# A change to a kernel

A Trainium2 kernel in raw Bass. Each change is traced through the code before it is run; then its result is given, and at the end why.

## The inputs

From the reference program:

~~~python
D_MODEL = 1024
BATCH = 1
SEQ = 256
DEPTH = 1
DEC_BATCH = 8
DEC_SEQ = 1
PAST_LEN = 2048
PAGE_SIZE = 128
POOL_WIDTH = D_MODEL // 2
POOL_GROUPS = 4
POOL_GROUP_DIM = POOL_WIDTH // POOL_GROUPS
POOL_WINDOWS = (2, 4, 8, 16)
POOL_HIST = max(POOL_WINDOWS) - 1
MLSTM_WIDTH = D_MODEL - POOL_WIDTH
MLSTM_HEADS = 4
HEAD_DIM = MLSTM_WIDTH // MLSTM_HEADS
CHUNK = 128
MIX_WIDTH = POOL_WIDTH + MLSTM_WIDTH
IN_COLS = POOL_WIDTH + 4 * MLSTM_WIDTH + 2 * MLSTM_HEADS
N_EXPERTS = 32
TOP_K = 4
D_FF = D_MODEL
SWIGLU_ALPHA = 1.702
SWIGLU_LIMIT = 7.0
MOE_BLOCK = 128
PLE_DIM = 256
DN_ALPHA = (2 * DEPTH) ** 0.25
DN_BETA = (8 * DEPTH) ** -0.25
LN_EPS = 1e-5
F32 = jnp.float32
kernel_name = 'hybrid_pool_mlstm_moe_deepnorm_step'
_drawn_inputs = setup_inputs
def setup_inputs(seed: int = 0) -> dict:
    key = jax.random.key(seed)
    ks = jax.random.split(key, 27)
    def nrm(k, shape, s):
        return s * jax.random.normal(k, shape, F32)
    H, dh = MLSTM_HEADS, HEAD_DIM
    return {
        'x_prompt': nrm(ks[0], (BATCH, SEQ, D_MODEL), 1.0),
        'x_sample': nrm(ks[1], (DEC_BATCH, DEC_SEQ, D_MODEL), 1.0),
        'state_pool': nrm(ks[2], (DEPTH, DEC_BATCH, POOL_HIST, POOL_WIDTH), 1.0),
        'state_mlstm_C': nrm(ks[3], (DEPTH, DEC_BATCH, H, dh, dh), 0.1),
        'state_mlstm_n': nrm(ks[4], (DEPTH, DEC_BATCH, H, dh), 0.1),
        'state_mlstm_m': nrm(ks[5], (DEPTH, DEC_BATCH, H), 0.5),
        'p_prompt': nrm(ks[6], (DEPTH, BATCH, SEQ, PLE_DIM), 1.0),
        'p_sample': nrm(ks[7], (DEPTH, DEC_BATCH, DEC_SEQ, PLE_DIM), 1.0),
        'w_in': nrm(ks[8], (DEPTH, D_MODEL, IN_COLS), D_MODEL ** -0.5),
        'b_i': nrm(ks[9], (DEPTH, H), 0.1),
        'b_f': jax.random.uniform(ks[10], (DEPTH, H), F32, 3.0, 6.0),
        'w_pool': nrm(ks[11], (DEPTH, POOL_GROUPS, POOL_GROUP_DIM, POOL_GROUP_DIM), POOL_GROUP_DIM ** -0.5),
        'pool_scale': 1.0 + nrm(ks[12], (DEPTH, POOL_WIDTH), 0.1),
        'mh_g': 1.0 + nrm(ks[13], (DEPTH, MLSTM_WIDTH), 0.1),
        'w_out': nrm(ks[14], (DEPTH, MIX_WIDTH, D_MODEL), DN_BETA * MIX_WIDTH ** -0.5),
        'ln1_g': 1.0 + nrm(ks[15], (DEPTH, D_MODEL), 0.1),
        'ln1_b': nrm(ks[16], (DEPTH, D_MODEL), 0.02),
        'w_router': nrm(ks[17], (DEPTH, D_MODEL, N_EXPERTS), D_MODEL ** -0.5),
        'b_router': nrm(ks[18], (DEPTH, N_EXPERTS), 0.01),
        'w_mlp1': nrm(ks[19], (DEPTH, N_EXPERTS, D_MODEL, 2 * D_FF), D_MODEL ** -0.5),
        'b_mlp1': nrm(ks[20], (DEPTH, N_EXPERTS, 2 * D_FF), 0.02),
        'w_mlp2': nrm(ks[21], (DEPTH, N_EXPERTS, D_FF, D_MODEL), DN_BETA * D_FF ** -0.5),
        'b_mlp2': nrm(ks[22], (DEPTH, N_EXPERTS, D_MODEL), 0.02),
        'ln2_g': 1.0 + nrm(ks[23], (DEPTH, D_MODEL), 0.1),
        'ln2_b': nrm(ks[24], (DEPTH, D_MODEL), 0.02),
        'w_ple': nrm(ks[25], (DEPTH, PLE_DIM, D_MODEL), DN_BETA * PLE_DIM ** -0.5),
        'w_ple_gate': nrm(ks[26], (DEPTH, D_MODEL, D_MODEL), D_MODEL ** -0.5),
    }
def setup_inputs(seed=0):
    import zlib
    import numpy as np
    out = dict(_drawn_inputs(seed))
    spreads = {}
    factors = {'b_router': 3.347, 'b_mlp1': 8.0, 'b_mlp2': 6.29, 'ln2_b': 2.974}
    for name, (base, spread) in spreads.items():
        noise = np.random.default_rng([zlib.crc32(name.encode()), seed]).standard_normal(out[name].shape)
        drawn = base * np.exp(spread * noise) if base else spread * noise
        out[name] = __import__('jax').numpy.asarray(drawn.astype(out[name].dtype))
    for name, factor in factors.items():
        out[name] = (out[name] * factor).astype(out[name].dtype)
    return out
~~~

## The kernel

This version passes the check below. Parts that the changes do not touch are left out, as marked.

~~~python
from contextlib import ExitStack
import numpy as np
import concourse.bass as bass
from concourse import mybir
F32 = mybir.dt.float32
BF16 = mybir.dt.bfloat16
I32 = mybir.dt.int32
U32 = mybir.dt.uint32
ALU = mybir.AluOpType
ACT = mybir.ActivationFunctionType
AX = mybir.AxisListType
P = 128
D = 1024
KD = D // P
SEQ = 256
SAMPLES = 8
TOK = SEQ + SAMPLES
CHUNKS = [(0, P), (P, P), (SEQ, SAMPLES)]
HEADS = 4
HD = 128
HIST = 15
WINDOWS = (2, 4, 8, 16)
STATES = SAMPLES * HEADS
EXPERTS = 32
TOPK = 4
FF = 1024
PLE = 256
# ... lines 28 to 33 stand in the diff
EPS = 1e-5
LIMIT = 7.0
SIG = 1.702
SLOTS = 16
SLOT = 2048
UNITS = 12
FIRST = 4
# ... lines 41 to 46 stand in the diff
C_HIST = C_EXP + EXPERTS
C_CNT = C_HIST + 4 * SAMPLES
C_RANK = C_CNT + 4 * 16
C_HALF = C_RANK + 3 * TOPK
# ... lines 51 to 56 left out
C_END = C_KIND + 2
# ... lines 58 to 70 left out
    for c, (t0, _) in enumerate(CHUNKS):
# ... lines 72 to 82 left out
def build(nc, consts, x_prompt, x_sample, state_pool, state_C, state_n, state_m, p_prompt, p_sample,
# ... lines 84 to 87 left out
    with ExitStack() as ctx:
        def sb(name, shape, dt=F32):
            return ctx.enter_context(nc.sbuf_tensor(name, shape, dt))
        sems = {}
        def sem(name):
            if name not in sems:
                sems[name] = ctx.enter_context(nc.semaphore(name))
            return sems[name]
        ctx.enter_context(nc.allow_non_contiguous_dma(reason="gate columns and small states"))
        ring = sb("ring", [P, SLOTS, SLOT])
        cst = sb("cst", [P, C_END])
# ... lines 99 to 104 left out
        wpool = sb("wpool", [P, 4, P])
        hist_mix = sb("hist_mix", [P, D])
# ... lines 107 to 110 left out
        srow = sb("srow", [STATES, 7, HD])
        scol = sb("scol", [P, 4, STATES])
        stat = sb("stat", [P, 64])
        bank = [ctx.enter_context(nc.psum_tensor(f"bank{b}", [P, 512], F32)) for b in range(8)]
        ident = cst[:, C_ID:C_ID + P]
        ones = cst[:, C_ONES:C_ONES + P]
        eps = cst[:, C_EPS:C_EPS + 1]
        xtok = xreg[:, :].rearrange("p (c d) -> p c d", c=3)
# ... lines 119 to 129 left out
        ROW_G, ROW_EMT, ROW_WK, ROW_SC = 0, 2, 4, 6
# ... lines 131 to 137 stand in the diff
        nout = small[0:HEADS, 36:37]
# ... lines 139 to 151 left out
        s_col = [stat[0:STATES, 2 + i:3 + i] for i in range(14)]
        (S_M0, S_LF, S_INTER, S_M, S_NM, S_DW, S_SC, S_EMT, S_QK, S_NQ, S_DEN, S_R, S_T, S_RSTD) = range(14)
# ... lines 154 to 162 left out
        scq = sb("scq", [P, STATES])[:, :]
# ... lines 164 to 173 stand in the diff
        qb = slots(12, 2, STATES * HD).rearrange("p (s k) -> p s k", s=STATES)
# ... lines 175 to 178 left out
        def part(n):
            off[0] += n
            return moe[:, off[0] - n:off[0]]
        info = part(6).rearrange("p (c v) -> p c v", c=3)
# ... lines 183 to 192 left out
        val_table = part(6 * TABLE).rearrange("p (c n v) -> p c n v", c=3, v=2)
# ... lines 194 to 211 stand in the diff
        x1T = xT
        q_row = nc.dram_tensor("q_row", (STATES, HD), F32).ap()
        k_row = nc.dram_tensor("k_row", (STATES, HD), F32).ap()
        ff_rows = nc.dram_tensor("ff_rows", (TOK * TOPK * 2, 512), F32).ap()
# ... lines 216 to 226 left out
        def unit_place(slot, u):
# ... lines 228 to 233 stand in the diff
            s = slot_of(body_unit)
            return sum(slot_of(v) == s for v in range(body_unit + 1))
        before = [2 if s < 4 else 1 if s < 10 else 0 for s in range(SLOTS)]
        @block.sync
        def _(sp):
            for c, (t0, n) in enumerate(CHUNKS):
                src = x_prompt[0, t0:t0 + n, :] if c < 2 else x_sample[:, 0, :]
                sp.dma_start(xtok[0:n, c, :], src).then_inc(sem(f"x_in{c}"), 16)
# ... lines 242 to 251 left out
            for g in range(3):
                rows_ = slice(g * EXPERTS, (g + 1) * EXPERTS)
                sp.dma_start(bsrc[rows_, 0:2 * FF], b_mlp1[0]).then_inc(sem("bias_in"), 16)
# ... lines 255 to 261 stand in the diff
# ... lines 262 to 265 left out
# ... lines 266 to 272 stand in the diff
            sp.dma_start(k_row, srow[:, SK, :]).then_inc(sem("qk_row"), 16)
            sp.wait_ge(sem("qk_row"), 32)
            sp.wait_ge(sem("bias_cast"), 3)
            sp.dma_start(kb, k_row.partition_broadcast(P)).then_inc(sem("kb_in"), 16)
# ... lines 277 to 279 left out
            for n in range(UNITS * STEP):
                s = slot_of(n)
                if n < UNITS:
                    if s < 10:
                        sp.wait_ge(sem("tile_ps"), 4 * (s // 2) + 4)
                    if s == 8:
                        sp.wait_ge(sem("mem_ps"), 2)
                        for c in range(2):
                            sp.dma_start(xtok[:, c, :], x_prompt[0, c * P:(c + 1) * P, :]).then_inc(sem("x_again"), 16)
# ... lines 289 to 306 left out
            npass = sp.value_load(extra[0:1, 0:1], min_val=0, max_val=PASSES - 1) + 1
# ... lines 308 to 312 left out
# ... lines 313 to 339 stand in the diff
        def _(pe):
# ... lines 341 to 356 left out
            last.then_inc(sem("gates_ps"), 1)
# ... lines 358 to 411 left out
            pe.matmul(bank[5][0:HEADS, 0:SEQ], ident[0:2 * HEADS, HEADS:2 * HEADS], gates[:, 0:SEQ],
# ... lines 413 to 419 stand in the diff
            pe.wait_ge(sem("rows_ready"), 1)
            for q in range(7):
                pe.transpose(bank[7][:, 4 * q:4 * q + 4], rows[:, q, :], ident[0:HEADS, 0:HEADS])
# ... lines 423 to 429 stand in the diff
# ... lines 430 to 432 left out
                pe.transpose(bank[6][0:STATES, i * HD:(i + 1) * HD], scol[:, i, :], ident).then_inc(sem("srow_ps"), 1)
# ... lines 434 to 445 left out
            for c in range(2):
# ... lines 447 to 453 stand in the diff
# ... lines 454 to 536 left out
            pe.transpose(bank[7][0:STATES, 0:P], scq, ident).then_inc(sem("scq_ps"), 1)
# ... lines 538 to 541 left out
            for h in range(HEADS):
                pe.transpose(bank[4][:, h * P:(h + 1) * P], CT[:, h, :], ident)
# ... lines 544 to 550 stand in the diff
                w = ring[:, k // 2, :].rearrange("p (k n) -> p k n", k=2)
# ... lines 552 to 566 left out
            for a in range(3):
                m = CHUNKS[a][1]
# ... lines 569 to 581 stand in the diff
# ... lines 582 to 587 left out
                for k in range(KD):
# ... lines 589 to 591 left out
# ... lines 592 to 598 stand in the diff
                gather()
                pe.wait_ge(sem("act_ready"), n + 1)
# ... lines 601 to 606 stand in the diff
                    pe.matmul(bank[4][BLOCK * h:BLOCK * (h + 1), :], sel[:, j % 2, :],
                              bias_parts[:, 2 * FF + 512 * h:2 * FF + 512 * h + 512], start=True, stop=False)
                for k in range(8):
# ... lines 610 to 618 left out
                    if k % 2 == 1:
# ... lines 620 to 625 stand in the diff
                for j in range(STEP):
# ... lines 627 to 655 stand in the diff
                    for k in range(4):
                        kk = 4 * half + k
# ... lines 658 to 672 stand in the diff
            counts = {}
            def step(ins, name="dve_chain"):
                counts[name] = counts.get(name, 0) + 1
                ins.then_inc(sem(name), 1)
                dve.wait_ge(sem(name), counts[name])
            TT = dve.tensor_tensor
            TS = dve.tensor_scalar
# ... lines 680 to 702 left out
            step(TT(s_spread.rearrange("g (b h) -> g b h", h=HEADS),
# ... lines 704 to 710 stand in the diff
# ... lines 711 to 731 left out
            step(STT(s_col[S_T], f_, -1.0, f_, ALU.mult, ALU.min), "soft_ready")
# ... lines 733 to 739 stand in the diff
# ... lines 740 to 781 left out
            step(TS(srow[:, SPROD, :], srow[:, SK, :], s_col[S_DW], None, ALU.mult))
# ... lines 783 to 789 stand in the diff
# ... lines 790 to 798 left out
            dve.engine_nop().then_inc(sem("vtok_done"), 1)
# ... lines 800 to 828 left out
            def mix_heads(c):
                dve.wait_ge(sem("hT_ps"), c + 1)
                dve.wait_ge(sem("tile_act"), 12)
                for h in range(HEADS):
                    ins = STT(mixT[:, 4 + h, c * P:(c + 1) * P], bank[6][:, h * P:(h + 1) * P], mhg[:, h:h + 1],
                              proj[:, T_O + h, c * P:(c + 1) * P], ALU.mult, ALU.mult)
                ins.then_inc(sem("hT_done"), 1)
# ... lines 836 to 847 left out
            step(TT(CT, CT, dec_b.unsqueeze(2).to_broadcast([P, HEADS, P]), ALU.mult))
# ... lines 849 to 855 stand in the diff
            step(STT(s_col[S_T], s_col[S_DEN], -1.0, s_col[S_DEN], ALU.mult, ALU.max))
# ... lines 857 to 861 left out
# ... lines 862 to 868 stand in the diff
                          proj[:, T_O + h, SEQ:TOK], ALU.mult, ALU.mult)
            ins.then_inc(sem("shT_done"), 1)
            def layer_norm(i, c, n, name):
                x = xtok[0:n, c, :]
                halves = [slice(0, 512), slice(512, 1024)]
                dve.wait_ge(sem("dve_chain"), counts["dve_chain"])
                step(dve.bn_aggr(ln_mv[0:n, :], ln_bn[0:n, :]), name + "_mv")
                for s in halves:
                    more(STT(x[:, s], x[:, s], ln_mv[0:n, 0:1], lnreg[0:n, s], ALU.subtract, ALU.mult))
                dve.wait_ge(sem(name + "_rstd"), i + 1)
                step(dve.reciprocal(ln_rstd[0:n, :], ln_rstd[0:n, :]))
                for h, s in enumerate(halves):
                    more(STT(x[:, s], x[:, s], ln_rstd[0:n, :], lnreg[0:n, D + 512 * h:D + 512 * h + 512],
                             ALU.mult, ALU.add), name + "_ready")
            def half_stats(n, half, x):
                more(dve.bn_stats(ln_bn[0:n, 6 * half:6 * half + 6], x))
# ... lines 885 to 941 left out
            def one_hot(n, parity):
                TT(onehot, cst[:, C_SLOT:C_SLOT + P].unsqueeze(1).to_broadcast([P, 3, P]),
                   pos_table[:, :, bass.ds(n, 1)].to_broadcast([P, 3, P]), ALU.is_equal).then_inc(sem("onehot_ready"), 1)
                dve.tensor_copy(info, val_table[:, :, bass.ds(n, 1), :].rearrange("p c o v -> p c (o v)"))\
# ... lines 946 to 957 stand in the diff
# ... lines 958 to 960 left out
                for q in range(2):
                    TS(glu[:, q, :], hb[q][:, 0, :], LIMIT, None, ALU.min).then_inc(sem("glu_ready"), 1)
                for q in range(2):
                    TS(lin[:, q, :], hb[q][:, 1, :], LIMIT, -LIMIT, ALU.min, ALU.max).then_inc(sem("lin_ready"), 1)
                dve.wait_ge(sem("lin_ready"), (n + 1) * 2)
                dve.wait_ge(sem("glu_ready"), (n + 1) * 2)
                STT(lin, lin, 1.0, glu, ALU.add, ALU.mult).then_inc(sem("h_read"), 1)
# ... lines 968 to 975 stand in the diff
            step(dve.tensor_reduce(gsum[:, 0:1], bank[4][:, 0:EXPERTS], AX.X, ALU.max))
            step(TS(gate4, cst[:, C_LIM:C_LIM + 4], gsum[:, 0:1], None, ALU.is_lt))
# ... lines 978 to 983 stand in the diff
# ... lines 984 to 986 left out
            for c, (t0, n) in enumerate(CHUNKS):
                dve.wait_ge(sem("pT_ps"), c + 1)
# ... lines 989 to 1015 stand in the diff
# ... lines 1016 to 1021 left out
            for g in (1, 3, 5):
                c = g // 2
                t0, n = CHUNKS[c]
# ... lines 1025 to 1027 left out
            act.wait_ge(sem("gates_ps"), 1)
            act.wait_ge(sem("gate_in"), 48)
            act.activation(gates[:, :], bank[6][0:2 * HEADS, 0:TOK], ACT.Identity, bias=gbias).then_inc(sem("gates_done"), 1)
            act.dma_start(srow[:, SN, :], state_n[0].rearrange("b h k -> (b h) k")).then_inc(sem("states_in"), 16)
            act.dma_start(s_col[S_M0], state_m.rearrange("o b h -> (b h) o")).then_inc(sem("states_in"), 16)
# ... lines 1033 to 1111 left out
            act.copy(urow[:, :], bank[7][0:HIST + SAMPLES, :]).then_inc(sem("cfin_done"), 1)
# ... lines 1113 to 1121 left out
            act.copy(ncol_out[:, :], bank[3][0:HEADS, 0:P]).then_inc(sem("cfin_done"), 1)
            act.copy(Cfin, bank[4][:, :].rearrange("p (h d) -> p h d", h=HEADS)).then_inc(sem("cfin_done"), 1)
            act.wait_ge(sem("s_mv_ready"), 1)
            root(s_col[S_RSTD], s_mv[:, 1:2], "h_rstd")
            def ln_root(i, c, name):
                n = CHUNKS[c][1]
                act.wait_ge(sem(name + "_mv"), i + 1)
# ... lines 1129 to 1136 stand in the diff
                             bank[6 + half][:, :].rearrange("p (k t) -> p k t", k=4)[:, :, 0:n])\
                       .then_inc(sem(name + "_done"), 1)
            def top_exp(i):
                n = CHUNKS[ORDER[i]][1]
                act.wait_ge(sem("top_ready"), i + 1)
                act.activation(gate4[0:n, :], top[0:n, 0:TOPK], ACT.Exp, bias=gsum[0:n, 0:1]).then_inc(sem("top_exp"), 1)
# ... lines 1143 to 1146 left out
                   .then_inc(sem("mix2_done"), 1)
# ... lines 1148 to 1183 stand in the diff
            def step(ins):
                chain[0] += 1
                ins.then_inc(sem("pool_chain"), 1)
                pool.wait_ge(sem("pool_chain"), chain[0])
            step(pool.memset(window[:, :, 0:16], 0.0))
            for g, w in enumerate(WINDOWS):
# ... lines 1190 to 1193 left out
                src, shift = 0, 1
                while shift < w:
                    step(pool.tensor_tensor(window[:, 1 - src, 16:], window[:, src, 16:],
                                            window[:, src, 16 - shift:16 + SEQ - shift], ALU.add))
                    src, shift = 1 - src, 2 * shift
# ... lines 1199 to 1207 left out
                step(pool.tensor_copy(ukeep[:, g, HIST:HIST + SAMPLES], u[:, SEQ:TOK]))
# ... lines 1209 to 1216 stand in the diff
            step(pool.tensor_tensor(Cst, Cst, scol[:, 0, :].unsqueeze(2).to_broadcast([P, STATES, HD]), ALU.mult))
            pool.wait_ge(sem("mem_ps"), 2)
            step(pool.memset(xtok[:, 2, :], 0.0))
            pool.dma_start(xtok[0:SAMPLES, 2, :], x_sample[:, 0, :]).then_inc(sem("x2_again"), 16)
# ... lines 1221 to 1223 left out
            step(pool.tensor_tensor(Cst, Cst, kb, ALU.add))
# ... lines 1225 to 1239 stand in the diff
            pool.dma_start(lnreg[:, D:2 * D], ln2_b.partition_broadcast(P).rearrange("p o d -> p (o d)"))\
# ... lines 1241 to 1254 stand in the diff
            npass = pool.value_load(extra[0:1, 0:1], min_val=0, max_val=PASSES - 1) + 1
# ... lines 1256 to 1276 left out
~~~

## The check

Each version is built for the chip and then run in the instruction-level simulator with its race detector on. The run must end, and the outputs must be finite and agree with the reference within bounds. A version can fail by a data race, a semaphore race, a deadlock, NaN or inf, wrong values, a read of memory that it has not written, or a refusal by the build. The simulator fills memory that was never written with NaN and refuses most reads of bytes that still belong to an earlier tile.

## Change 1, to the kernel above

~~~diff
--- before.py
+++ after.py
@@ -28,6 +28,7 @@
 BLOCK = 64
 PASSES = -(-TOK // BLOCK)
 STEP = 4
+BUFFERS = STEP
 TABLE = PASSES * EXPERTS + 2 * STEP
 FAR = 16384.0
 ALPHA = 2.0 ** 0.25
@@ -41,6 +42,7 @@
 COLUMNS_IN = (0, 512, 1024, 1536, 2048)
 T_U, T_Q, T_K, T_V, T_O = range(0, 20, 4)
 TILES = 20
+LAST_ORDER = (2, 0, 1)
 ORDER = (0, 2, 1)
 C_ID, C_CAUSAL, C_BEFORE, C_ONES, C_SLOT = 0, 128, 256, 384, 512
 C_EXP = 640
@@ -131,7 +133,6 @@
         maxdiag = [xreg[0:HEADS, 2048 + 512 * c:2560 + 512 * c].rearrange("p (h t) -> p h t", h=HEADS)
                    for c in range(2)]
         gates = sb("gates", [2 * HEADS, TOK])
-        fgate = sb("fgate", [HEADS, SEQ])
         gcol = small[:, 0:28]
         dec_b = small[:, 28:32]
         nstate = small[:, 32:36]
@@ -164,10 +165,11 @@
         s_spread = small[0:2 * HEADS, 54:86]
         ukeep = sb("ukeep", [P, 4, HIST + SAMPLES])
         urow = sb("urow", [HIST + SAMPLES, 4 * P])
-        SMALL_OUTS = 8
+        SMALL_OUTS = 4
         Cfin = window[:, :, :].rearrange("p a t -> p (a t)")[:, 0:512].rearrange("p (h d) -> p h d", h=HEADS)
         mix2 = hist_mix[0:SAMPLES, :]
         SQ, SK, SV, SN, SCQ, SY, SPROD = range(7)
+        fgate = srow[0:HEADS, SCQ:SCQ + 2, :].rearrange("h i d -> h (i d)")
         def slots(s, n, width):
             return ring[:, s:s + n, :].rearrange("p s f -> p (s f)")[:, 0:width]
         Cst = slots(10, 2, STATES * HD).rearrange("p (s k) -> p s k", s=STATES)
@@ -194,18 +196,19 @@
         mask = part(3 * EXPERTS).rearrange("p (c e) -> p c e", c=3)
         assert off[0] <= T_O * TOK
         onehot = part(3 * P).rearrange("p (c s) -> p c s", c=3)
-        xgT = part(512).rearrange("p (k s) -> p k s", k=KD)
+        xgT = part(512).rearrange("p (q h s) -> p q h s", q=4, h=2)
         glu = part(512).rearrange("p (q f) -> p q f", q=2)
         lin = part(512).rearrange("p (q f) -> p q f", q=2)
         sig = part(512).rearrange("p (q f) -> p q f", q=2)
         act_out = part(512)
         assert off[0] <= TILES * TOK
         mix_flat = mixT[:, :, :].rearrange("p k n -> p (k n)")
-        aT = mix_flat[:, 0:512].rearrange("p (m s) -> p m s", m=4)
-        eout = mix_flat[:, 512:1536].rearrange("p (b d) -> p b d", b=2)
+        eout = mix_flat[:, 0:BUFFERS * 512].rearrange("p (b d) -> p b d", b=BUFFERS)
+        aT = wpool[:, :, :]
+        xg = hist_mix[:, 0:512].rearrange("p (q d) -> p q d", q=4)
         sel = sb("sel", [3 * EXPERTS, 2, BLOCK], BF16)
-        egate = sb("egate", [P, 2])
-        erow = sb("erow", [P, 2], U32)
+        egate = sb("egate", [P, BUFFERS])
+        erow = sb("erow", [P, BUFFERS], U32)
         idx8 = sb("idx8", [P, 8], U32)
         extra = sb("extra", [P, 1], I32)
         wrout = sb("wrout", [P, KD, EXPERTS])
@@ -228,6 +231,8 @@
             if u < 8:
                 return ring[:, slot, :]
             return ring[:, slot, :].rearrange("p (a f) -> p a f", a=2)
+        def ff_sum(c):
+            return slots(10 + 2 * c, 2, 4096).rearrange("p (k d) -> p k d", k=TOPK)
         def slot_of(body_unit):
             return (FIRST + body_unit) % SLOTS
         def landings(body_unit):
@@ -255,7 +260,7 @@
                 sp.dma_start(bsrc[rows_, 2 * FF:3 * FF], b_mlp2[0]).then_inc(sem("bias_in"), 16)
             load_block(3)
             load_block(4)
-            sp.dma_start(Cst, state_C[0].rearrange("b h v k -> v (b h) k")).then_inc(sem("C_in"), 16)
+            sp.dma_start(Cst, state_C[0].rearrange("b h v k -> v (b h) k")).then_inc(sem("cq_in"), 16)
             def load_w_out(s):
                 sp.wait_ge(sem("tile_ps"), 4 * (s // 2) + 4)
                 sp.dma_start(ring[:, s, :].rearrange("p (k n) -> p k n", k=2),
@@ -266,7 +271,7 @@
             sp.wait_ge(sem("srow_ready"), 1)
             sp.dma_start(q_row, srow[:, SQ, :]).then_inc(sem("qk_row"), 16)
             sp.wait_ge(sem("qk_row"), 16)
-            sp.dma_start(qb, q_row.partition_broadcast(P)).then_inc(sem("qb_in"), 16)
+            sp.dma_start(qb, q_row.partition_broadcast(P)).then_inc(sem("cq_in"), 16)
             load_w_out(2)
             load_w_out(3)
             sp.wait_ge(sem("srow_ready"), 2)
@@ -313,27 +318,38 @@
             used = npass * (EXPERTS * UNITS)
             def wait_slot(s):
                 sp.wait_ge(sem("units_used"), used + ((s - FIRST) % SLOTS + 1 - SLOTS))
-            for i in range(4):
+            def load_gate_weights(i):
                 wait_slot(4 + i)
                 sp.dma_start(ring[:, 4 + i, :].rearrange("p (k n) -> p k n", k=2),
                              w_ple_gate[0, 256 * i:256 * i + 256, :].rearrange("(k p) n -> p k n", p=P))\
                   .then_inc(sem("wpg_in"), 16)
+            for i in range(3):
+                load_gate_weights(i)
             wait_slot(9)
             sp.dma_start(ring[:, 8, :].rearrange("p (k n) -> p k n", k=2),
-                         w_ple[0].rearrange("(k p) n -> p k n", p=P)).then_inc(sem("wple_in"), 16)
+                         w_ple[0].rearrange("(k p) n -> p k n", p=P)).then_inc(sem("ple_in"), 16)
             for c, (t0, n) in enumerate(CHUNKS):
                 src = p_prompt[0, 0, t0:t0 + n, :] if c < 2 else p_sample[0, :, 0, :]
-                sp.dma_start(ring[0:n, 9, c * PLE:(c + 1) * PLE], src).then_inc(sem("p_in"), 16)
-            sp.wait_ge(sem("rows_out"), npass * (16 * EXPERTS))
-            for c, (t0, n) in enumerate(CHUNKS):
-                sp.dma_start(slots(10 + 2 * c, 2, 4096)[0:n, :],
-                             ff_rows.rearrange("(t r) f -> t (r f)", r=2 * TOPK)[t0:t0 + n, :])\
-                  .then_inc(sem(f"ff_in{c}"), 16)
-            for c, (t0, n) in enumerate(CHUNKS):
-                sp.wait_ge(sem("y_done"), c + 1)
+                sp.dma_start(ring[0:n, 9, c * PLE:(c + 1) * PLE], src).then_inc(sem("ple_in"), 16)
+            sent = npass * (16 * EXPERTS // STEP) + 16
+            for j in range(BUFFERS):
+                sp.wait_ge(sem(f"rows_out{j}"), sent)
+            for c in LAST_ORDER:
+                t0, n = CHUNKS[c]
+                if c == 1:
+                    load_gate_weights(3)
+                for part_ in range(2):
+                    sp.dma_start(ff_sum(c)[0:n, 2 * part_:2 * part_ + 2, :].rearrange("p k d -> p (k d)"),
+                                 ff_rows.rearrange("(t r) f -> t (r f)", r=2 * TOPK)
+                                 [t0:t0 + n, 2048 * part_:2048 * part_ + 2048]).then_inc(sem(f"ff_in{part_}{c}"), 16)
+            for i, c in enumerate(LAST_ORDER):
+                t0, n = CHUNKS[c]
                 dst = y_prompt[0, t0:t0 + n, :] if c < 2 else y_sample[:, 0, :]
-                sp.dma_start(dst, xtok[0:n, c, :]).then_inc(sem("y_out"), 16)
-            sp.wait_ge(sem("y_out"), 48)
+                for half in range(2):
+                    sp.wait_ge(sem("y_done"), 2 * i + half + 1)
+                    s = slice(512 * half, 512 * half + 512)
+                    sp.dma_start(dst[:, s], xtok[0:n, c, s]).then_inc(sem("y_out"), 16)
+            sp.wait_ge(sem("y_out"), 96)
             sp.wait_ge(sem("C_out"), 16)
             sp.wait_ge(sem("small_out"), 16 * SMALL_OUTS)
         @block.tensor
@@ -413,7 +429,7 @@
                       start=True, stop=True)
             pe.wait_ge(sem("spread_ready"), 1)
             pe.matmul(bank[5][0:STATES, SEQ:SEQ + 2], s_spread, cst[0:2 * HEADS, C_KIND:C_KIND + 2],
-                      start=True, stop=True).then_inc(sem("gsel_ps"), 1)
+                      start=True, stop=True).then_inc(sem("gates_ps"), 1)
             for t in range(1, 6):
                 project(t)
             pe.wait_ge(sem("hist_done"), 1)
@@ -423,7 +439,7 @@
             pe.matmul(bank[7][:, 28:32], ones[0:HEADS, :], ddiag, start=True, stop=True).then_inc(sem("gcol_ps"), 1)
             for c in range(2):
                 pe.matmul(bank[2 + c][:, :], ones[0:HEADS, :], maxdiag[c].rearrange("p h t -> p (h t)"),
-                          start=True, stop=True).then_inc(sem("max_ps"), 1)
+                          start=True, stop=True).then_inc(sem("scores_ps"), 1)
             def sample_rows(i):
                 pe.wait_ge(sem("scol_ready"), i + 1)
                 if i == 0:
@@ -447,7 +463,7 @@
                 for h in range(HEADS):
                     last = pe.matmul(bank[4 + c][:, h * P:(h + 1) * P], proj[:, T_K + h, c * P:(c + 1) * P],
                                      proj[:, T_Q + h, c * P:(c + 1) * P], start=True, stop=True)
-                last.then_inc(sem("score_ps"), 1)
+                last.then_inc(sem("scores_ps"), 1)
             pool_mix(0)
             project(14)
             pe.wait_ge(sem("sdiag_ready"), 1)
@@ -544,7 +560,7 @@
             pe.transpose(bank[3][0:HEADS, 0:P], nstate, ident).then_inc(sem("cfin_ps"), 1)
             pe.wait_ge(sem("sh_ready"), 1)
             pe.transpose(bank[7][:, P:P + STATES], srow[:, SY, :], ident[0:STATES, 0:STATES])\
-              .then_inc(sem("shT_ps"), 1)
+              .then_inc(sem("scq_ps"), 1)
             pe.wait_ge(sem("shT_done"), 1)
             pe.wait_ge(sem("cfin_done"), 3)
             for k in range(KD):
@@ -569,13 +585,17 @@
                 last = pe.matmul(bank[4][:, 0:EXPERTS], ones[0:m, :], mask[0:m, a, :], start=(a == 0), stop=(a == 2))
             last.then_inc(sem("pos_ps"), 1)
             def gather():
-                for c in range(3):
-                    pe.matmul(bank[5][:, 0:2], onehot[:, c, :], info[:, c, :], start=(c == 0), stop=(c == 2))
-                for k in range(KD):
-                    for c in range(3):
-                        last = pe.matmul(bank[2][:, k * BLOCK:(k + 1) * BLOCK], xtok[:, c, k * P:(k + 1) * P],
-                                         onehot[:, c, 0:BLOCK], start=(c == 0), stop=(c == 2))
+                for c, (_, n) in enumerate(CHUNKS):
+                    pe.matmul(bank[5][:, 0:2], onehot[0:n, c, :], info[0:n, c, :], start=(c == 0), stop=(c == 2))
+                for c, (_, n) in enumerate(CHUNKS):
+                    for h in range(2):
+                        last = pe.matmul(bank[2][BLOCK * h:BLOCK * (h + 1), :], onehot[0:n, c, 0:BLOCK],
+                                         xtok[0:n, c, 512 * h:512 * h + 512], start=(c == 0), stop=(c == 2))
                 last.then_inc(sem("gathered"), 1)
+            def turn_gathered():
+                for q in range(4):
+                    last = pe.transpose(bank[6][:, q * P:(q + 1) * P], xg[:, q, :], ident)
+                last.then_inc(sem("xgT_ps"), 1)
             def expert(n, j):
                 i4 = n - j
                 pe.wait_ge(sem("xg_done"), n * 3 + 3)
@@ -592,7 +612,7 @@
                     for q in range(2):
                         for t in range(2):
                             col = FF * t + 512 * q
-                            last = pe.matmul(bank[q][BLOCK * t:BLOCK * (t + 1), :], xgT[:, k, :],
+                            last = pe.matmul(bank[q][BLOCK * t:BLOCK * (t + 1), :], xgT[:, k % 4, k // 4, :],
                                              ring[:, s, col:col + 512], start=False, stop=(k == KD - 1))
                     last.then_inc(sem("units_used"), 1)
                 pe.wait_ge(sem("onehot_ready"), n * 3 + 6)
@@ -601,6 +621,8 @@
                 for m in range(4):
                     last = pe.transpose(bank[3][:, m * P:(m + 1) * P], act_out[:, m * P:(m + 1) * P], ident)
                 last.then_inc(sem("aT_ps"), 1)
+                pe.wait_ge(sem("xg_copied"), n + 2)
+                turn_gathered()
                 pe.wait_ge(sem("aT_done"), n + 1)
                 pe.wait_ge(sem("out_done"), n + 1)
                 for h in range(2):
@@ -620,6 +642,8 @@
                         last.then_inc(sem("units_used"), 1)
             pe.wait_ge(sem("onehot_ready"), 3)
             gather()
+            pe.wait_ge(sem("xg_copied"), 1)
+            turn_gathered()
             pe.wait_ge(sem("passes_ready"), 1)
             npass = pe.value_load(extra[0:1, 0:1], min_val=0, max_val=PASSES - 1) + 1
             with pe.Fori(0, npass * EXPERTS, STEP) as n:
@@ -627,29 +651,31 @@
                     expert(n + j, j)
             pe.wait_ge(sem("out_done"), npass * EXPERTS + 1)
             pe.wait_ge(sem("xg_done"), npass * (3 * EXPERTS) + 3)
-            pe.wait_ge(sem("p_in"), 48)
+            pe.wait_ge(sem("ple_in"), 64)
             for c, (t0, n) in enumerate(CHUNKS):
                 for k in range(2):
                     last = pe.transpose(bank[c][:, k * P:k * P + n],
                                         ring[0:n, 9, c * PLE + k * P:c * PLE + (k + 1) * P], ident[0:n, 0:n])
                 last.then_inc(sem("pT_ps"), 1)
-            pe.wait_ge(sem("wple_in"), 16)
             pT = ring[:, 9, 768:768 + 2 * TOK].rearrange("p (k n) -> p k n", k=2)
             wple_sb = ring[:, 8, :].rearrange("p (k n) -> p k n", k=2)
-            for c, (t0, n) in enumerate(CHUNKS):
-                pe.wait_ge(sem("pT_done"), c + 1)
+            for i, c in enumerate(LAST_ORDER):
+                t0, n = CHUNKS[c]
+                pe.wait_ge(sem("pT_done"), 3)
                 for half in range(2):
-                    g = 2 * c + half
+                    g = 2 * i + half
                     if g >= 2:
                         pe.wait_ge(sem("ple_done"), g - 1)
                     for k in range(2):
                         last = pe.matmul(bank[4 + half][0:n, :], pT[:, k, t0:t0 + n],
                                          wple_sb[:, k, half * 512:half * 512 + 512], start=(k == 0), stop=(k == 1))
                     last.then_inc(sem("ple_ps"), 1)
-            pe.wait_ge(sem("wpg_in"), 64)
-            for c, (t0, n) in enumerate(CHUNKS):
+            def gate_weights(k):
+                return ring[:, 4 + k // 2, :].rearrange("p (k n) -> p k n", k=2)[:, k % 2, :]
+            for i, c in enumerate(LAST_ORDER):
+                t0, n = CHUNKS[c]
                 for half in range(2):
-                    g = 2 * c + half
+                    g = 2 * i + half
                     pe.wait_ge(sem("ln2_ready"), g + 1)
                     if g >= 2:
                         pe.wait_ge(sem("x2T_done"), g - 1)
@@ -658,15 +684,22 @@
                         last = pe.transpose(bank[6 + half][:, k * P:k * P + n],
                                             xtok[0:n, c, kk * P:(kk + 1) * P], ident[0:n, 0:n])
                     last.then_inc(sem("x2T_ps"), 1)
-                pe.wait_ge(sem("x2T_done"), 2 * c + 2)
+                pe.wait_ge(sem("x2T_done"), 2 * i + 2)
+                pe.wait_ge(sem("wpg_in"), 64)
+                if c == 2:
+                    for k in range(KD):
+                        for q in range(4):
+                            last = pe.matmul(bank[3][32 * q:32 * q + n, 0:256], x1T[:, k, t0:t0 + n],
+                                             gate_weights(k)[:, 256 * q:256 * q + 256],
+                                             start=(k == 0), stop=(k == KD - 1))
+                    last.then_inc(sem("gate_ps"), 2)
+                    continue
+                pe.wait_ge(sem("ple_done"), 6)
                 for half in range(2):
-                    g = 2 * c + half
-                    if g >= 4:
-                        pe.wait_ge(sem("sig_done"), g - 3)
                     for k in range(KD):
-                        w = ring[:, 4 + k // 2, :].rearrange("p (k n) -> p k n", k=2)
-                        last = pe.matmul(bank[g % 4][0:n, :], x1T[:, k, t0:t0 + n],
-                                         w[:, k % 2, half * 512:half * 512 + 512], start=(k == 0), stop=(k == KD - 1))
+                        last = pe.matmul(bank[(0, 1, 2, 4)[2 * c + half]][0:n, :], x1T[:, k, t0:t0 + n],
+                                         gate_weights(k)[:, half * 512:half * 512 + 512],
+                                         start=(k == 0), stop=(k == KD - 1))
                     last.then_inc(sem("gate_ps"), 1)
         @block.vector
         def _(dve):
@@ -704,7 +737,7 @@
                     gates[:, SEQ:TOK].unsqueeze(2).to_broadcast([2 * HEADS, SAMPLES, HEADS]),
                     cst[0:2 * HEADS, C_HEAD:C_HEAD + STATES].rearrange("g (b h) -> g b h", h=HEADS), ALU.mult),
                  "spread_ready")
-            dve.wait_ge(sem("gsel_ps"), 1)
+            dve.wait_ge(sem("gates_ps"), 2)
             step(dve.tensor_copy(fgate[:, :], bank[5][0:HEADS, 0:SEQ]))
             step(STT(softp, fgate[:, :], -1.0, fgate[:, :], ALU.mult, ALU.min), "soft_ready")
             empty_tile(2)
@@ -733,7 +766,7 @@
             dve.wait_ge(sem("gcol_ps"), 1)
             step(dve.tensor_copy(small[:, 0:32], bank[7][:, 0:32]), "gcol_done")
             for c in range(2):
-                dve.wait_ge(sem("max_ps"), c + 1)
+                dve.wait_ge(sem("scores_ps"), c + 1)
                 for h in range(HEADS):
                     g0 = 4 * (ROW_G + c) + h
                     more(TS(decayed[:, c, h, :], bank[2 + c][:, h * P:(h + 1) * P], gcol[:, g0:g0 + 1], 0.0,
@@ -783,7 +816,7 @@
             step(STT(srow[:, SN, :], srow[:, SN, :], s_col[S_SC], srow[:, SPROD, :], ALU.mult, ALU.add), "sn_ready")
             step(TS(sdiag, ident[0:STATES, 0:STATES], s_col[S_SC], None, ALU.mult), "sdiag_ready")
             for c in range(2):
-                dve.wait_ge(sem("score_ps"), c + 1)
+                dve.wait_ge(sem("scores_ps"), c + 3)
                 more(TT(decayed[:, c], decayed[:, c], bank[4 + c][:, :].rearrange("p (h t) -> p h t", h=HEADS),
                         ALU.mult), "decayed_ready")
             empty_tile(14)
@@ -849,7 +882,6 @@
             step(TT(CT, CT, bank[4][:, :].rearrange("p (h d) -> p h d", h=HEADS), ALU.add))
             step(TT(nstate, nstate, dec_b, ALU.mult))
             step(TT(nstate, nstate, bank[3][:, 16:20], ALU.add), "ct_ready")
-            mix_heads(1)
             dve.wait_ge(sem("scq_ps"), 1)
             step(TS(srow[:, SCQ, :], bank[7][0:STATES, 0:P], s_col[S_SC], None, ALU.mult))
             step(STT(srow[:, SY, :], srow[:, SV, :], s_col[S_QK], srow[:, SCQ, :], ALU.mult, ALU.add))
@@ -862,7 +894,8 @@
             dve.wait_ge(sem("h_rstd"), 3)
             step(dve.reciprocal(s_col[S_RSTD], s_col[S_RSTD]))
             step(TS(srow[:, SY, :], srow[:, SY, :], s_mv[:, 0:1], s_col[S_RSTD], ALU.subtract, ALU.mult), "sh_ready")
-            dve.wait_ge(sem("shT_ps"), 1)
+            mix_heads(1)
+            dve.wait_ge(sem("scq_ps"), 2)
             for h in range(HEADS):
                 ins = STT(mixT[:, 4 + h, SEQ:TOK],
                           bank[7][:, P:P + STATES].rearrange("p (b h) -> p h b", h=HEADS)[:, h, :], mhg[:, h:h + 1],
@@ -946,12 +979,14 @@
                    .then_inc(sem("onehot_ready"), 1)
                 dve.tensor_copy(sel[:, parity, :], cst[0:3 * EXPERTS, bass.ds(n + C_SEL, 1)]
                                 .to_broadcast([3 * EXPERTS, BLOCK])).then_inc(sem("onehot_ready"), 1)
-            def gathered(n, parity):
+            def gathered(n, buffer):
                 dve.wait_ge(sem("gathered"), n + 1)
-                TS(erow[:, parity:parity + 1], bank[5][:, 0:1], 2.0, cst[:, C_HALF:C_HALF + 1], ALU.mult, ALU.add)\
+                TS(erow[:, buffer:buffer + 1], bank[5][:, 0:1], 2.0, cst[:, C_HALF:C_HALF + 1], ALU.mult, ALU.add)\
                     .then_inc(sem("xg_done"), 1)
-                dve.tensor_copy(egate[:, parity:parity + 1], bank[5][:, 1:2]).then_inc(sem("xg_done"), 1)
-                dve.tensor_copy(xgT, bank[2][:, :].rearrange("p (k s) -> p k s", k=KD)).then_inc(sem("xg_done"), 1)
+                dve.tensor_copy(egate[:, buffer:buffer + 1], bank[5][:, 1:2]).then_inc(sem("xg_done"), 1)
+            def turned(n):
+                dve.wait_ge(sem("xgT_ps"), n + 1)
+                dve.tensor_copy(xgT, bank[6][:, :].rearrange("p (q h s) -> p q h s", q=4, h=2)).then_inc(sem("xg_done"), 1)
             def expert(n, j):
                 dve.wait_ge(sem("gathered"), n + 1)
                 dve.wait_ge(sem("out_done"), n + 1)
@@ -968,8 +1003,9 @@
                 dve.wait_ge(sem("h_read"), n + 2)
                 dve.wait_ge(sem("sig_ready"), n + 1)
                 TT(act_out.rearrange("p (q f) -> p q f", q=2), lin, sig, ALU.mult).then_inc(sem("act_ready"), 1)
-                dve.wait_ge(sem("rows_left"), n + 1)
-                gathered(n + 1, (j + 1) % 2)
+                dve.wait_ge(sem("rows_left"), n + 2)
+                gathered(n + 1, (j + 1) % BUFFERS)
+                turned(n + 1)
             dve.wait_ge(sem("dve_chain"), counts["dve_chain"])
             dve.engine_nop().then_inc(sem("h_read"), 1)
             one_hot(0, 0)
@@ -978,6 +1014,7 @@
             step(dve.tensor_reduce(gsum[:, 1:2], gate4, AX.X, ALU.add))
             step(dve.tensor_copy(extra[:, :], gsum[:, 1:2]), "passes_ready")
             gathered(0, 0)
+            turned(0)
             dve.wait_ge(sem("passes_ready"), 1)
             npass = dve.value_load(extra[0:1, 0:1], min_val=0, max_val=PASSES - 1) + 1
             with dve.Fori(0, npass * EXPERTS, STEP) as n:
@@ -989,27 +1026,29 @@
                 dve.tensor_copy(pT[:, :, t0:t0 + n], bank[c][:, 0:2 * P].rearrange("p (k t) -> p k t", k=2)[:, :, 0:n])\
                    .then_inc(sem("pT_done"), 1)
             dve.wait_ge(sem("ln2_in"), 32)
-            for c, (t0, n) in enumerate(CHUNKS):
-                f = slots(10 + 2 * c, 2, 4096)[0:n, :].rearrange("p (k d) -> p k d", k=TOPK)
-                dve.wait_ge(sem(f"ff_in{c}"), 16)
-                step(TT(f[:, 0:2, :], f[:, 0:2, :], f[:, 2:4, :], ALU.add))
+            for i, c in enumerate(LAST_ORDER):
+                n = CHUNKS[c][1]
+                f = ff_sum(c)[0:n]
+                dve.wait_ge(sem(f"ff_in0{c}"), 16)
                 step(STT(xtok[0:n, c, :], xtok[0:n, c, :], ALPHA, f[:, 0, :], ALU.mult, ALU.add))
                 step(TT(xtok[0:n, c, :], xtok[0:n, c, :], f[:, 1, :], ALU.add))
+                dve.wait_ge(sem(f"ff_in1{c}"), 16)
+                step(TT(xtok[0:n, c, :], xtok[0:n, c, :], f[:, 2, :], ALU.add))
                 for half in range(2):
-                    half_stats(n, half, xtok[0:n, c, 512 * half:512 * half + 512])
-                layer_norm(c, c, n, "ln2")
+                    x = xtok[0:n, c, 512 * half:512 * half + 512]
+                    step(TT(x, x, f[:, 3, 512 * half:512 * half + 512], ALU.add))
+                    half_stats(n, half, x)
+                layer_norm(i, c, n, "ln2")
+            for i, c in enumerate(LAST_ORDER):
+                n = CHUNKS[c][1]
                 for half in range(2):
-                    dve.wait_ge(sem("x2T_ps"), 2 * c + half + 1)
-                    dve.tensor_copy(x1T[:, 4 * half:4 * half + 4, t0:t0 + n],
-                                    bank[6 + half][:, :].rearrange("p (k t) -> p k t", k=4)[:, :, 0:n])\
-                       .then_inc(sem("x2T_done"), 1)
-            for c, (t0, n) in enumerate(CHUNKS):
-                f = slots(10 + 2 * c, 2, 4096)[0:n, :].rearrange("p (k d) -> p k d", k=TOPK)
-                dve.wait_ge(sem("sig_done"), 2 * c + 2)
-                dve.wait_ge(sem("ple_done"), 2 * c + 2)
-                ple = ring[0:n, c, 0:D]
-                step(TT(f[:, 0, :], f[:, 0, :], ple, ALU.mult))
-                step(TT(xtok[0:n, c, :], xtok[0:n, c, :], f[:, 0, :], ALU.add), "y_done")
+                    s = slice(512 * half, 512 * half + 512)
+                    gate = ff_sum(c)[0:n, 0, s]
+                    dve.wait_ge(sem("sig_done"), 4 if c == 2 else 2 * i + half + 3)
+                    dve.wait_ge(sem("ple_done"), 2 * i + 2)
+                    dve.wait_ge(sem("x2T_ps"), 2 * i + 2)
+                    step(TT(gate, gate, ring[0:n, c, s], ALU.mult))
+                    step(TT(xtok[0:n, c, s], xtok[0:n, c, s], gate, ALU.add), "y_done")
         @block.scalar
         def _(act):
             act.dma_start(cst[:, :], consts).then_inc(sem("cst_in"), 16)
@@ -1129,8 +1168,8 @@
                 if i:
                     act.wait_ge(sem(name + "_ready"), 2 * i)
                 root(ln_rstd[0:n, :], ln_mv[0:n, 1:2], name + "_rstd")
-            def turned(i, name):
-                t0, n = CHUNKS[ORDER[i]]
+            def turned(i, c, name):
+                t0, n = CHUNKS[c]
                 for half in range(2):
                     act.wait_ge(sem(name + "_ps"), 2 * i + half + 1)
                     act.copy(x1T[:, 4 * half:4 * half + 4, t0:t0 + n],
@@ -1148,36 +1187,49 @@
             ln_root(1, 2, "ln1")
             ln_root(2, 1, "ln1")
             for i in range(3):
-                turned(i, "x1T")
+                turned(i, ORDER[i], "x1T")
                 top_exp(i)
             def expert(n, j):
                 act.wait_ge(sem("glu_ready"), n * 2 + 2)
                 act.activation(sig, glu, ACT.Sigmoid, scale=SIG).then_inc(sem("sig_ready"), 1)
+                act.wait_ge(sem("gathered"), n + 2)
+                act.copy(hist_mix[:, 0:512], bank[2][:, :]).then_inc(sem("xg_copied"), 1)
                 act.wait_ge(sem("aT_ps"), n + 1)
                 act.copy(aT, bank[3][:, :].rearrange("p (m s) -> p m s", m=4)).then_inc(sem("aT_done"), 1)
                 act.wait_ge(sem("units_used"), n * UNITS + UNITS)
                 act.wait_ge(sem("rows_left"), n + 1)
-                act.activation(eout[:, j % 2, :], bank[4][:, :], ACT.Copy, scale=egate[:, j % 2:j % 2 + 1])\
+                act.activation(eout[:, j, :], bank[4][:, :], ACT.Copy, scale=egate[:, j:j + 1])\
                    .then_inc(sem("out_done"), 1)
+            act.wait_ge(sem("gathered"), 1)
+            act.copy(hist_mix[:, 0:512], bank[2][:, :]).then_inc(sem("xg_copied"), 1)
             act.nop().then_inc(sem("out_done"), 1)
             act.wait_ge(sem("passes_ready"), 1)
             npass = act.value_load(extra[0:1, 0:1], min_val=0, max_val=PASSES - 1) + 1
             with act.Fori(0, npass * EXPERTS, STEP) as n:
                 for j in range(STEP):
                     expert(n + j, j)
-            for c, (t0, n) in enumerate(CHUNKS):
+            for i, c in enumerate(LAST_ORDER):
+                n = CHUNKS[c][1]
                 for half in range(2):
-                    act.wait_ge(sem("ple_ps"), 2 * c + half + 1)
+                    act.wait_ge(sem("ple_ps"), 2 * i + half + 1)
                     act.copy(ring[0:n, c, 512 * half:512 * half + 512], bank[4 + half][0:n, :])\
                        .then_inc(sem("ple_done"), 1)
-            for c, (t0, n) in enumerate(CHUNKS):
-                ln_root(c, c, "ln2")
-            for c, (t0, n) in enumerate(CHUNKS):
-                f = slots(10 + 2 * c, 2, 4096)[0:n, :]
+            for i, c in enumerate(LAST_ORDER):
+                ln_root(i, c, "ln2")
+                turned(i, c, "x2T")
+            for i, c in enumerate(LAST_ORDER):
+                n = CHUNKS[c][1]
+                act.wait_ge(sem("gate_ps"), 2 * i + 1)
+                gate = ff_sum(c)[0:n, 0, :]
+                if c == 2:
+                    for q in range(4):
+                        act.activation(gate[:, 256 * q:256 * q + 256], bank[3][32 * q:32 * q + n, 0:256], ACT.Sigmoid)\
+                           .then_inc(sem("sig_done"), 1)
+                    continue
                 for half in range(2):
-                    act.wait_ge(sem("gate_ps"), 2 * c + half + 1)
-                    act.activation(f[:, 512 * half:512 * half + 512], bank[(2 * c + half) % 4][0:n, :], ACT.Sigmoid)\
-                       .then_inc(sem("sig_done"), 1)
+                    act.wait_ge(sem("gate_ps"), 2 * i + half + 1)
+                    act.activation(gate[:, 512 * half:512 * half + 512],
+                                   bank[(0, 1, 2, 4)[2 * c + half]][0:n, :], ACT.Sigmoid).then_inc(sem("sig_done"), 1)
         @block.gpsimd
         def _(pool):
             chain = [0]
@@ -1209,8 +1261,7 @@
                 step(pool.tensor_tensor(u[:, SEQ:TOK], hs, u[:, SEQ:TOK], ALU.subtract))
                 step(pool.tensor_tensor(u[:, 0:SEQ], window[:, src, 16:], u[:, 0:SEQ], ALU.subtract))
                 pool.engine_nop().then_inc(sem("z_ready"), 1)
-            pool.wait_ge(sem("C_in"), 16)
-            pool.wait_ge(sem("qb_in"), 16)
+            pool.wait_ge(sem("cq_in"), 32)
             step(pool.tensor_tensor(qb, qb, Cst, ALU.mult))
             pool.engine_nop().then_inc(sem("scq_parts"), 1)
             pool.wait_ge(sem("sbc_done"), 1)
@@ -1225,15 +1276,15 @@
             pool.engine_nop().then_inc(sem("Cnew_done"), 1)
             pool.dma_start(C_sample[0].rearrange("b h v k -> v (b h) k"), Cst).then_inc(sem("C_out"), 16)
             pool.wait_ge(sem("cfin_done"), 3)
-            pool.dma_start(pool_prompt[0, 0], urow[0:HIST, :]).then_inc(sem("small_out"), 16)
             pool.dma_start(pool_sample[0, :, HIST - 1, :], urow[HIST:HIST + SAMPLES, :]).then_inc(sem("small_out"), 16)
             pool.dma_start(C_prompt[0, 0].rearrange("h v k -> v h k"), Cfin).then_inc(sem("small_out"), 16)
             pool.dma_start(n_prompt[0, 0], ncol_out[:, :]).then_inc(sem("small_out"), 16)
             pool.dma_start(m_prompt[0].rearrange("b h -> h b"), m2).then_inc(sem("small_out"), 16)
             pool.wait_ge(sem("sn_ready"), 1)
-            pool.dma_start(n_sample[0].rearrange("b h k -> (b h) k"), srow[:, SN, :]).then_inc(sem("small_out"), 16)
-            pool.dma_start(m_sample.rearrange("o b h -> (b h) o"), s_col[S_M]).then_inc(sem("small_out"), 16)
-            pool.dma_start(pool_sample[0, :, 0:HIST - 1, :], state_pool[0, :, 1:HIST, :]).then_inc(sem("small_out"), 16)
+            pool.dma_start(n_sample[0].rearrange("b h k -> (b h) k"), srow[:, SN, :]).then_inc(sem("rows_out0"), 16)
+            pool.dma_start(m_sample.rearrange("o b h -> (b h) o"), s_col[S_M]).then_inc(sem("rows_out1"), 16)
+            pool.dma_start(pool_sample[0, :, 0:HIST - 1, :], state_pool[0, :, 1:HIST, :]).then_inc(sem("rows_out2"), 16)
+            pool.dma_start(pool_prompt[0, 0], urow[0:HIST, :]).then_inc(sem("rows_out3"), 16)
             pool.wait_ge(sem("ln1_ready"), 6)
             pool.dma_start(lnreg[:, 0:D], ln2_g.partition_broadcast(P).rearrange("p o d -> p (o d)"))\
                 .then_inc(sem("ln2_in"), 16)
@@ -1241,14 +1292,16 @@
                 .then_inc(sem("ln2_in"), 16)
             def expert(n, j):
                 pool.wait_ge(sem("out_done"), n + 2)
-                pool.wait_ge(sem("xg_done"), n * 3 + 3)
+                pool.wait_ge(sem("xg_done"), n * 3 + 6)
                 pool.sem_inc(sem("scatters"), 1)
                 pool.indirect_dma_start(out=ff_rows, out_offset=bass.IndirectOffsetOnAxis(
-                    ap=erow[:, j % 2:j % 2 + 1], axis=0), in_=eout[:, j % 2, :], in_offset=None,
-                    bounds_check=last_row, oob_is_err=False).then_inc(sem("rows_out"), 16)
-                pool.wait_ge(sem("rows_out"), n * 16 + 16)
+                    ap=erow[:, j:j + 1], axis=0), in_=eout[:, j, :], in_offset=None,
+                    bounds_check=last_row, oob_is_err=False).then_inc(sem(f"rows_out{j}"), 16)
+                k = (j - 2) % BUFFERS
+                pool.wait_ge(sem(f"rows_out{k}"), (n - j) * (16 // STEP) + (32 if j >= 2 else 16))
                 pool.sem_inc(sem("rows_left"), 1)
-            pool.engine_nop().then_inc(sem("rows_left"), 1)
+            for _ in range(2):
+                pool.engine_nop().then_inc(sem("rows_left"), 1)
             pool.wait_ge(sem("passes_ready"), 1)
             last_row = pool.alloc_register("last_row")
             pool.reg_mov(last_row, TOK * TOPK * 2 - 1)
~~~

### Trace

1. Hunks in order.
- Constants: `BUFFERS = 4`, `LAST_ORDER = (2, 0, 1)`.
- `fgate` moves into `srow[0:4, 4:6, :]`; `SMALL_OUTS` 8 to 4.
- `xgT` is viewed as (q h s); `eout` gets 4 buffers in `mix_flat`; `aT` goes to `wpool`, `xg` to `hist_mix`; `egate` and `erow` get 4 columns.
- `ff_sum`. Merged semaphores `cq_in`, `gates_ps`, `scores_ps`, `scq_ps`, `ple_in`.
- sync tail: `rows_out0..3`, two `ff_in` parts per chunk, half-row outputs.
- tensor: gather into bank 2 by column halves, transposes into bank 6, tail in the new order with sample gates in bank 3.
- vector: `mix_heads(1)` later, `turned`, tail.
- scalar: copy of bank 2, four `eout` buffers, tail.
- gpsimd: scatters on four semaphores, two starting increments of `rows_left`.

2. Merged semaphores. `cq_in` receives 16 from Cst and 16 from qb; the reader waits 32, so both are complete. `gates_ps` goes to 1 at the gates and 2 at the spread; both come from PE, and the waits are 1 and 2. `scores_ps` takes 1, 2 from the maxima and 3, 4 from the scores; DVE waits `c + 1` and `c + 3`. `scq_ps` is 1 then 2. `ple_in` is 16 + 3·16 = 64, and PE waits 64. PE increments arrive in program order, as the Trainium skill states for matmuls.

3. `fgate` covers SCQ and SY, 2·128 = 256 columns on 4 partitions. Printed writes of SCQ and SY come late on DVE, after `scq_ps`; `softp` is formed much earlier. The later readers of `fgate` are left out, but the gate rows feed the maxima that precede those writes. No printed line conflicts.

4. Moved `mix_heads(1)`. DVE now waits for `h_rstd` 3 before it increments `hT_done` to 2. Could PE need that count before the sample path finishes? Printed PE lines go from the scq transpose to CT, `sh_ready`, shT and `shT_done`; none waits for `hT_done`. Four lines there (538 to 541) are left out, so a small doubt remains.

5. Aliases. `mixT` holds 8·264 = 2112 columns per partition and `eout` needs 2048. `wpool` is [128, 4, 128], which matches `aT`. ACT writes `aT` after `aT_ps`, long after PE has finished the pool mix. ACT first writes `xg` in `hist_mix` after `gathered` 1, which PE signals after DVE's `onehot_ready`; DVE's normalisation of chunk 2, which uses the mix2 values, precedes that. All 128 partitions of `xg` are written by the copy.

6. Gather layout. Bank 2 partition 64h + s, column 128q + p holds feature 512h + 128q + p of slot s. The transpose gives bank 6 [p, 128q + 64h + s]. Feature block k = 4h + q is read as `xgT[:, k % 4, k // 4, :]`: k = 5 gives q = 1, h = 1, which is feature 512 + 128 + p. Correct. The two halves have open accumulation groups in one bank, but in different quadrants; the Trainium skill's PSUM page says that such groups are independent. Dropping rows 8..127 of chunk 2 is harmless, since that chunk holds 8 tokens.

7. Bank 2, bank 6 and `hist_mix` over trips. In expert n PE gathers n+1 (`gathered` = n+2), ACT copies (`xg_copied` = n+2), PE transposes (`xgT_ps` = n+2), DVE copies (`xg_done` = 3n+6). PE's next gather follows its own wait for `xg_copied`, so bank 2 is free. Bank 6 is rewritten only after PE waited `xg_done` 3n+3. ACT's next write of `hist_mix` waits for a gather that PE completes after the earlier transposes. DVE overwrites `xgT` only after `xgT_ps` n+2, and the first-layer matmuls precede that on PE.

8. Scatter counts. `rows_out0..3` start with 16 from the state outputs.
- n=0: waits `rows_out2` ≥ 16. n=1: `rows_out3` ≥ 16. No scatter on those two has been issued yet.
- n=2: `rows_out0` ≥ 32, which is the initial copy plus scatter 0, everything issued on it.
- n=4: 4·4 + 16 = 32 on `rows_out2`. n=6: 16 + 32 = 48 on `rows_out0`: initial, scatters 0 and 4.
- Last: each semaphore receives 16 + npass·8·16, and `sent` = npass·128 + 16.
Each wait needs the whole sum issued on its semaphore, so a partial DMA cannot stand in for another.

9. Buffer reuse. `rows_left` starts at 2. ACT at n waits n+1, so Pool has finished expert n−2, which waited for scatter n−4; `eout[n % 4]` is free. DVE in expert n waits n+2, so Pool has finished expert n−1 and scatter n−3 is complete; `erow[(n+1) % 4]` is free. `egate` of that column was read by ACT at n−3, and `out_done` n+1 covers it.

10. Cycle? Pool n needs `xg_done` 3n+6 from DVE n; DVE n needs Pool n−1; ACT n needs Pool n−2; PE n needs ACT's copy, which ACT issues before waiting on `aT_ps`. Every back reference goes to a smaller n or an earlier line of the same trip. It closes for n=0 with the two starting increments.

11. Two scatters into `ff_rows` may now be in flight. Do they touch the same bytes? Each token, choice and half has its own row (`TOK * TOPK * 2` rows), the half being added by `C_HALF`, and unused slots appear meant for rows beyond the bound. Table building is left out. The bytes are disjoint; a detector counting the whole tensor per indirect write would object, and that is not visible.

12. Tail loads. `part_` 0 brings choices 0 and 1, `part_` 1 choices 2 and 3; DVE waits `ff_in0c` before f[0], f[1] and `ff_in1c` before f[2], f[3]. The fourth gate-weight load needs only `units_used`, and PE waits `wpg_in` 64.

13. Tail banks. Chunk 2 gates write bank 3 at partitions 0, 32, 64, 96, 8 rows each, in separate quadrants. The `gate_ps` increment is by 2, after the last of the in-order matmuls; the Trainium skill's overview gives compute increments as 1, which leaves a doubt about the builder. ACT waits 1, then 3, 4, then 5, 6. Its output starts at partition 0 from inputs at 32q; these are quadrant starts. Chunks 0 and 1 use banks 0, 1, 2, 4: `pT_done` 3 clears the first three, `ple_done` 6 clears bank 4.

14. `sig_done` reaches 4, then 5, 6, then 7, 8; DVE waits 4, and `2 * i + half + 3` = 5, 6, 7, 8. `x2T_ps` 2i+2 orders PE's reads of `xtok` before DVE's final writes. ACT's `ln_root(i)` then `turned(i)` matches DVE and PE: `ln2_ready` 2i precedes `ln_rstd` reuse. `y_done` is 2i+half+1, six stores give 96, and `small_out` counts its four DMAs.

15. Weighing. No printed line yields a certain fault. The remaining doubts are the overlapping scatters, the increment of 2 and the unseen PE lines of step 4. The riskiest new access is the reuse of `eout` and `erow` under scatters in flight, closed by `pool.wait_ge(sem(f"rows_out{k}"), ...)` ahead of `rows_left`. The forecast is a pass.

Verdict before the run: it passes the check (chance of passing: 77 in 100).

### Result

The version passed the check.

## Why change 1 passed

A near version failed with a semaphore race:

~~~text
SemaphoreRace: Pool (I-3436) increments semaphore 244:rows_left from 2 to 3 and is not ordered after DVE (I-2706)'s wait for it >= 2, which can be met by Pool (I-3404) (incremented it to 2) and also by this update: on hardware the wait may pass after either.
~~~

From that version to this one (the hunks that bear on the fault; 5 others are left out):

~~~diff
--- before.py
+++ after.py
@@ -1292,5 +1293,5 @@
             def expert(n, j):
                 pool.wait_ge(sem("out_done"), n + 2)
-                pool.wait_ge(sem("xg_done"), n * 3 + 3)
+                pool.wait_ge(sem("xg_done"), n * 3 + 6)
                 pool.sem_inc(sem("scatters"), 1)
                 pool.indirect_dma_start(out=ff_rows, out_offset=bass.IndirectOffsetOnAxis(
~~~

The near version broke at `rows_left`. Two `engine_nop` increments start it at 2, and in expert 0 DVE executes `dve.wait_ge(sem("rows_left"), n + 2)`, a wait for 2. Pool's `sem_inc` then makes it 3. The message reports an increment that can also meet a wait and is not ordered after it; such an increment must be ordered after that wait or after the increments that the wait counted.

The near version had `pool.wait_ge(sem("xg_done"), n * 3 + 3)`. For n = 0 that is 3, already reached by `gathered(0, 0)` and `turned(0)` before the loop. Pool's other gate, `out_done` 2, follows from `act_ready`, which DVE signals before its `rows_left` wait. The `rows_out2` wait concerns only an earlier DMA. So nothing printed put the increment after DVE's wait, and the message names exactly that pair, Pool 2 to 3 against DVE `>= 2`.

With `n * 3 + 6` Pool waits for 6. The increments 4 and 5 come from `gathered(n + 1, ...)` and 6 from `turned(n + 1)`, all after the DVE wait on the same engine. No cycle results: DVE n needs Pool n−1 only. ACT's own wait, `n + 1`, precedes its `out_done` increment, on which Pool waits. The differing thresholds of the state and scatter DMAs do not remove this race.

The trace in hindsight. The forecast was right. Step 10 held the deciding fact, "Pool n needs `xg_done` 3n+6 from DVE n", but used it only to exclude a cycle. No step asked whether Pool's `rows_left` increment is ordered after DVE's wait, and step 15 named the `rows_out` wait as the closing line instead. Steps 8 and 9 recount correctly: 32 at n=4, 48 at n=6, and scatter n−3 complete for `erow`. Step 11 undercounts: Pool issues scatter n before it waits for scatter n−2, so up to three scatters can be in flight, not two; the rows they write are the same question either way. Steps 3, 4 and 11 rested partly on left-out lines. The pass settles for the simulator the doubts about overlapping scatters, the `gate_ps` increment of 2 and the moved `mix_heads(1)`; on a chip they are not run.

To carry over. When a change raises a semaphore's starting count to let a producer run ahead, check for each waiter that the producer's next increment is ordered after that wait, through something the waiting engine signals later, or after the increments that the wait counts.
